# A change to a kernel

A Trainium2 kernel in raw Bass. Each change is traced through the code before it is run; then its result is given, and at the end why.

## The inputs

From the reference program:

~~~python
D_MODEL = 1024
BATCH = 1
SEQ = 512
DEPTH = 2
N_MIXERS = 4
NORM_EPS = 1e-6
NEG_INF = -1e30
D_FF = 2816
RET_HEADS = 4
RET_DK = D_MODEL // RET_HEADS
RET_DV = 2 * RET_DK
RET_CHUNK = 128
ROPE_BASE = 10000.0
NSA_HEADS = 16
NSA_GROUPS = 4
NSA_HPG = NSA_HEADS // NSA_GROUPS
NSA_DH = D_MODEL // NSA_HEADS
NSA_CMP_LEN = 32
NSA_CMP_STRIDE = 16
NSA_CMP_HID = 4 * NSA_DH
NSA_SEL_LEN = 64
NSA_N_SEL = 16
NSA_WINDOW = 512
NSA_Q_BLOCK = 32
NSA_FORCE_BONUS = 1e4
SSD_D_INNER = 2 * D_MODEL
SSD_HEADDIM = 64
SSD_HEADS = SSD_D_INNER // SSD_HEADDIM
SSD_GROUPS = 4
SSD_HPG = SSD_HEADS // SSD_GROUPS
SSD_STATE = 128
SSD_CONV = 4
SSD_CONV_DIM = SSD_D_INNER + 2 * SSD_GROUPS * SSD_STATE
SSD_CHUNK = 256
DIL_PATTERN = ((128, 1), (512, 4), (2048, 16))
DIL_HEADS = 8
DIL_DH = D_MODEL // DIL_HEADS
DIL_Q_BLOCK = 128
kernel_name = "hybrid_interleaved_retnet_nsa_ssd_dilated"
~~~

The reference program's inputs, by name, type and shape:

~~~text
x: float32 [1, 512, 1024]
norm_ffn1: float32 [2, 1024]
ffn1_w_in: float32 [2, 1024, 5632]
ffn1_w_out: float32 [2, 2816, 1024]
norm_mix: float32 [2, 1024]
norm_ffn2: float32 [2, 1024]
ffn2_w_in: float32 [2, 1024, 5632]
ffn2_w_out: float32 [2, 2816, 1024]
norm_final: float32 [1024]
ret_w_in: float32 [1, 1024, 6144]
ret_gn_gain: float32 [1, 2048]
ret_w_out: float32 [1, 2048, 1024]
nsa_w_in: float32 [1, 1024, 2608]
nsa_cmp_pos: float32 [1, 2, 32, 64]
nsa_cmp_w1: float32 [1, 2, 2048, 256]
nsa_cmp_w2: float32 [1, 2, 256, 64]
nsa_w_out: float32 [1, 1024, 1024]
ssd_w_in: float32 [0, 1024, 5152]
ssd_conv_w: float32 [0, 4, 3072]
ssd_conv_b: float32 [0, 3072]
ssd_dt_bias: float32 [0, 32]
ssd_a_log: float32 [0, 32]
ssd_d: float32 [0, 32]
ssd_norm: float32 [0, 2048]
ssd_w_out: float32 [0, 2048, 1024]
dil_w_in: float32 [0, 1024, 9216]
dil_w_out: float32 [0, 1024, 1024]
~~~

## The kernel

This version passes the check below. Parts that the changes do not touch are left out, as marked.

~~~python
from contextlib import ExitStack
import numpy as np
import concourse.bass as bass
import concourse.mybir as mybir
F32 = mybir.dt.float32
F32R = mybir.dt.float32r
BF16 = mybir.dt.bfloat16
ACT = mybir.ActivationFunctionType
ALU = mybir.AluOpType
AX_X = mybir.AxisListType.X
ds = bass.ds
P = 128
SEQ = 512
# ... lines 14 to 16 left out
TOK_TILES = SEQ // P
D_TILES = D_MODEL // P
UNIT = 2048
PAIR = 2 * P
FF_PAIRS = D_FF // PAIR
RET_HEADS = 4
RET_DK = D_MODEL // RET_HEADS
RET_DV = 2 * RET_DK
RET_E_TILES = RET_DV // P
RET_K0 = RET_HEADS * RET_DK
RET_V0 = 2 * RET_K0
RET_G0 = RET_V0 + RET_HEADS * RET_DV
# ... lines 29 to 35 left out
N_GATES = 3 * NSA_HEADS
# ... lines 37 to 45 left out
NEG_RAW = -1e30 / NSA_SCALE
SEL_LEN, N_SEL, WINDOW = 64, 16, 512
# ... lines 48 to 54 stand in the diff
N_PHASES = len(PHASE_USES)
FFN_NO = {0: 0, 2: 1, 3: 2, 5: 3}
RET_PHASE, NSA_PHASE = 1, 4
USES0 = [[sum(u[s] for u in PHASE_USES[:ph]) for s in range(3)] for ph in range(N_PHASES)]
OUT0 = [sum(PHASE_OUT[:ph]) for ph in range(N_PHASES + 1)]
OUT_READY0 = [n // D_TILES * (D_TILES - 1) for n in OUT0]
ROW_NORM = [0, 16, 32, 8, 24, 40, 48]
ROW_GN = 56
ROW_POS = 72
N_ROWS = ROW_POS + 2 * CMP_K_TILES
ITEMS = [(pair, ib, par) for pair in range(2) for ib in range(TOK_TILES) for par in range(2)]
N_ITEMS = len(ITEMS)
LATE_ITEMS = 4
BATCHES = [(pair, ib, pars) for pair in range(2) for ib in range(TOK_TILES)
           for pars in (((0, 1),) if ib < 2 else ((0,), (1,)))]
BATCH_OF = [next(b for b, (pair, ib, pars) in enumerate(BATCHES) if (pair, ib) == (i[0], i[1]) and i[2] in pars)
# ... lines 71 to 74 left out
MID_SQUARES = RET_HEADS * RET_E_TILES
WORK = 9472
V_WORDS = TOK_TILES * 2 * NSA_HKV
# ... lines 78 to 83 stand in the diff
    return m + (RET_HEADS if m > RET_PHASE else 0)
def sums_before(m):
    return (D_TILES - 1) * m + ((RET_E_TILES - 1) * RET_HEADS if m > RET_PHASE else 0)
def width(ib):
    return (ib + 1) * P
def build(nc, t):
# ... lines 90 to 94 left out
    with ctx:
        staged = [sb(f"staged{s}", [P, UNIT]) for s in range(3)]
        w_hi_all = sb("w_hi", [P, 3, UNIT], F32R)
        w_lo_all = sb("w_lo", [P, 3, UNIT], F32R)
        w_hi = [w_hi_all[:, s, :] for s in range(3)]
        w_lo = [w_lo_all[:, s, :] for s in range(3)]
        h = sb("h", [P, D_TILES, SEQ])
        u_hi = sb("u_hi", [P, D_TILES, SEQ], F32R)
        u_lo = sb("u_lo", [P, D_TILES, SEQ], F32R)
# ... lines 104 to 120 left out
        cols = sb("cols", [P, N_ROWS])
# ... lines 122 to 150 left out
        decay = area("ret", RET_HEADS * SEQ)
# ... lines 152 to 198 left out
        bank = [banks2[b // 2][:, b % 2, :] for b in range(8)]
        loaded = [sem(f"loaded{s}") for s in range(3)]
        split_hi = [sem(f"split_hi{s}") for s in range(3)]
        split_lo = [sem(f"split_lo{s}") for s in range(3)]
        unit_used = [sem(f"unit_used{s}") for s in range(3)]
# ... lines 204 to 216 left out
        h_added = sem("h_added")
# ... lines 218 to 225 left out
        u_ready = sem("u_ready")
# ... lines 227 to 250 left out
        out_scaled = sem("out_scaled")
# ... lines 252 to 263 left out
        ckv_ready = sem("ckv_ready")
# ... lines 265 to 274 left out
        v_all_ready = sem("v_all_ready")
# ... lines 276 to 314 left out
        def _(sp):
            def load(slot, use, pieces):
                if not isinstance(use, int) or use > 0:
                    sp.wait_ge(split_lo[slot], use)
                for dst, src in pieces:
                    sp.dma_start(dst, src).then_inc(loaded[slot], 16)
# ... lines 321 to 338 left out
            def load_nsa(g, s):
# ... lines 340 to 343 left out
                load(2, s[2] + g, [(out_view(staged[2][:]), nsa_w_out[:, ds(g * 2, 2), :])])
# ... lines 345 to 357 left out
            load(0, 0, [(in_view(staged[0][:]), ffn_w_in[0][:, :, 0:PAIR])])
            load(1, 0, [(in_view(staged[1][:]), ffn_w_in[0][:, :, D_FF:D_FF + PAIR])])
# ... lines 360 to 366 left out
            with sp.Fori(1, FF_PAIRS) as j:
# ... lines 368 to 370 left out
            sp.dma_start(decay, t["c_decay"]).then_inc(ret_loaded, 16)
            with sp.Fori(0, RET_HEADS) as hd:
                load_ret(hd)
            with sp.Fori(0, FF_PAIRS) as j:
                load_ffn(2, j)
            with sp.Fori(0, FF_PAIRS) as j:
                load_ffn(3, j)
            s = USES0[NSA_PHASE]
            for c in range(2):
                load(c, s[c], [(in_view(staged[c][:]),
                                nsa_w_in[:, :, NSA_KV0 + c * NSA_HKV:NSA_KV0 + (c + 1) * NSA_HKV])])
            load(2, s[2], [(staged[2][:, 0:D_TILES * N_GATES].rearrange("p (k c) -> p k c", k=D_TILES),
# ... lines 383 to 389 stand in the diff
                load_nsa(g, [n + first for n, first in zip(s, NSA_FIRST)])
            load_ffn(5, 0, KEY_PIECES)
            with sp.Fori(1, FF_PAIRS) as j:
                load_ffn(5, j)
            for n in range(2 * TOK_TILES):
                half, a = n // TOK_TILES, n % TOK_TILES
                sp.wait_ge(y_copied[a % 2], 2 * half + a // 2 + 1)
                sp.dma_start(t["out"][0, a * P:(a + 1) * P, half * SEQ:(half + 1) * SEQ],
                             x_tok[:, a, half * SEQ:(half + 1) * SEQ]).then_inc(stored, 16)
            sp.wait_ge(stored, 16 * 2 * TOK_TILES)
        def loaded_value(slot, use, group=None):
            if slot == 1 and group is not None:
                return (USES0[NSA_PHASE][1] + NSA_FIRST[1]) * 16 + (group + 1) * (16 * KEY_PIECES)
            return use * 16 + 16
        def item_scores(n):
            pair, ib, par = ITEMS[n]
            at = par * width(ib) if len(BATCHES[BATCH_OF[n]][2]) == 2 else 0
            return banks2[BATCH_OF[n] % 2][:, :, at:at + width(ib)]
        @block.tensor
        def _(pe):
            def products(out, l_hi, l_lo, r_hi, r_lo, first, last):
                pe.matmul(out, l_hi, r_hi, start=first, stop=False)
                pe.matmul(out, l_hi, r_lo, start=False, stop=False)
                return pe.matmul(out, l_lo, r_hi, start=False, stop=last)
            def project_pair(slot, banks, ready, need_u=None, between=None):
                hi, lo = in_view(w_hi[slot]), in_view(w_lo[slot])
                for i, b in enumerate(banks):
                    for k in range(D_TILES):
                        if need_u is not None and i == 0:
                            pe.wait_ge(u_ready, need_u + k + 1)
                        m = products(b, hi[:, k, i * P:(i + 1) * P], lo[:, k, i * P:(i + 1) * P],
                                     u_hi[:, k, :], u_lo[:, k, :], k == 0, k == D_TILES - 1)
# ... lines 422 to 425 left out
                m.then_inc(unit_used[slot], 1)
# ... lines 427 to 441 left out
            def ffn_a(ph, j, need_u=None):
                pe.wait_ge(split_lo[0], USES0[ph][0] + j + 1)
# ... lines 444 to 446 left out
            def ffn_b(ph, j, between=None):
                pe.wait_ge(split_lo[1], USES0[ph][1] + j + 1)
# ... lines 449 to 451 left out
            def out_tiles(tiles, ks):
                hi, lo = out_view(w_hi[2]), out_view(w_lo[2])
                for d, b in tiles:
# ... lines 455 to 457 left out
                    if ks[-1] == 1:
                        m.then_inc(out_ready if d < D_TILES - 1 else unit_used[2], 1)
            def ffn_out(ph, i, last=False):
                f = 2 * FF_PAIRS * FFN_NO[ph]
                before = OUT0[ph] + D_TILES + i * D_TILES
                pe.wait_ge(split_lo[2], USES0[ph][2] + i + 1)
# ... lines 464 to 484 left out
            def retention_head(hd, first=False):
                s = USES0[RET_PHASE]
                pe.wait_ge(split_lo[0], s[0] + hd * 3 + 1)
                if not first:
                    pe.wait_ge(out_scaled, hd * 8 - 2)
                project_pair(0, bank[0:2], qk_ready, need_u=D_TILES * RET_PHASE if first else None)
                pe.wait_ge(split_lo[1], s[1] + hd * 3 + 1)
                if first:
                    norm_sums(RET_PHASE)
                else:
                    pe.wait_ge(out_scaled, hd * 8)
                project_pair(1, bank[2:4], qk_ready, between=(lambda: norm_spread(RET_PHASE)) if first else None)
                if first:
                    pe.wait_ge(rstd_copied, RET_PHASE + 1)
                for n, slot, use in ((0, 2, s[2] + hd * 2), (1, 0, s[0] + hd * 3 + 1)):
                    hi, lo = v_view(w_hi[slot]), v_view(w_lo[slot])
                    pe.wait_ge(split_lo[slot], use + 1)
# ... lines 502 to 508 left out
                    m.then_inc(unit_used[slot], 1)
# ... lines 510 to 516 left out
                for n, slot, use in ((0, 1, s[1] + hd * 3 + 1), (1, 2, s[2] + hd * 2 + 1)):
                    pe.wait_ge(split_lo[slot], use + 1)
# ... lines 519 to 528 left out
                def out(n, tiles):
                    hi, lo = out_view(w_hi[n]), out_view(w_lo[n])
                    for d in tiles:
# ... lines 532 to 535 left out
                        if d == D_TILES - 1:
                            m.then_inc(unit_used[n], 1)
                        elif n == 1:
                            m.then_inc(out_ready, 1)
                pe.wait_ge(split_lo[0], s[0] + hd * 3 + 3)
# ... lines 541 to 546 left out
                pe.wait_ge(split_lo[1], s[1] + hd * 3 + 3)
# ... lines 548 to 553 left out
            def compression():
                s = USES0[NSA_PHASE]
                pe.wait_ge(split_lo[0], s[0] + 1)
                project_pair(0, bank[0:2], ct_ready, need_u=D_TILES * NSA_PHASE)
                norm_sums(NSA_PHASE)
                hi = w_hi[2][:, 0:D_TILES * N_GATES].rearrange("p (k c) -> p k c", k=D_TILES)
                lo = w_lo[2][:, 0:D_TILES * N_GATES].rearrange("p (k c) -> p k c", k=D_TILES)
                pe.wait_ge(split_lo[2], s[2] + 1)
                for k in range(D_TILES):
                    m = products(bank[7][0:N_GATES, :], hi[:, k, :], lo[:, k, :], u_hi[:, k, :], u_lo[:, k, :],
                                 k == 0, k == D_TILES - 1)
                m.then_inc(unit_used[2], 1)
                def after_first():
                    norm_spread(NSA_PHASE)
                    pe.wait_ge(gates_copied, 1)
                    for a in range(TOK_TILES):
                        m = pe.transpose(bank[7][:, a * N_GATES:(a + 1) * N_GATES],
                                         gates_fm[0:N_GATES, a * P:(a + 1) * P], ident[0:N_GATES, 0:N_GATES])
# ... lines 572 to 595 stand in the diff
                    pe.wait_ge(cx_split, 2 * c + half + 1)
                    pe.wait_ge(split_lo[slot], s[slot] + use + 1)
                    for k in range(D_TILES):
                        kk = half * D_TILES + k
                        m = products(bank[4 + c][0:N_WIN, 0:CMP_HID], c_xhi[:, kk, :], c_xlo[:, kk, :], hi[:, k, :],
                                     lo[:, k, :], kk == 0, kk == CMP_K_TILES - 1)
                    m.then_inc(unit_used[slot], 1)
                def turn_hidden(c):
                    pe.wait_ge(chid_silu, c + 1)
                    if c == 1:
                        pe.wait_ge(chid_copied, 1)
                    for m2 in range(2):
# ... lines 608 to 619 stand in the diff
                    m = pe.matmul(bank[7][:, 0:N_WIN], c_w2[:, 0, m2, :], c_hid[:, m2, :], start=m2 == 0, stop=m2 == 1)
                m.then_inc(ckv_ready, 1)
# ... lines 622 to 629 left out
                m.then_inc(ckv_ready, 1)
            def nsa_group(g):
                s = USES0[NSA_PHASE]
                before = OUT0[NSA_PHASE] + D_TILES + g * D_TILES
                hi, lo = key_view(w_hi[1]), key_view(w_lo[1])
                pe.wait_ge(split_lo[1], s[1] + g + (NSA_FIRST[1] + 1))
                pe.wait_ge(v_all_set, TOK_TILES)
                pe.wait_ge(h_added, before - 3)
                for k in range(D_TILES):
                    m = products(bank[0], hi[:, k, :], lo[:, k, :], u_hi[:, k, :], u_lo[:, k, :],
                                 k == 0, k == D_TILES - 1)
                m.then_inc(unit_used[1], 1)
                pe.wait_ge(split_lo[0], s[0] + g + (NSA_FIRST[0] + 1))
# ... lines 643 to 647 left out
                for n in range(8):
# ... lines 649 to 651 left out
                    m = products(bank[4][:, n * 2 * CMP_PAD:(n + 1) * 2 * CMP_PAD].rearrange("p (a n) -> p a n", a=2),
# ... lines 653 to 655 left out
                def scores(b):
# ... lines 657 to 659 left out
                    elif b > 1:
                        last = batch_end(BATCH_OF.index(b - 2))
                        pe.wait_ge(s_exp, g * (2 * N_ITEMS) + 2 * (last + 1))
# ... lines 663 to 671 left out
                def turn(n):
                    pair, ib, par = ITEMS[n]
                    for br in range(2):
                        pe.wait_ge(p_ready, g * (2 * N_ITEMS) + (2 * n + br + 1))
                        if n >= 1:
                            pe.wait_ge(pt_copied[br], g * N_ITEMS + n)
# ... lines 678 to 681 left out
                def values(n):
                    pair, ib, par = ITEMS[n]
                    o = bank[6 + pair][par * NSA_DH:(par + 1) * NSA_DH, ib * P:(ib + 1) * P]
                    for br in range(2):
                        pe.wait_ge(pt_copied[br], g * N_ITEMS + (n + 1))
# ... lines 687 to 701 left out
                for n in range(N_ITEMS + 1):
                    if n < N_ITEMS and n == batch_end(n) and BATCH_OF[n] + 2 < len(BATCHES):
                        scores(BATCH_OF[n] + 2)
# ... lines 705 to 713 left out
                    if n == N_ITEMS // 2 + 1:
# ... lines 715 to 721 left out
                    if n < N_ITEMS:
                        turn(n)
                pe.wait_ge(split_lo[2], s[2] + g + (NSA_FIRST[2] + 1))
# ... lines 725 to 734 left out
            for a in range(TOK_TILES):
                pe.wait_ge(x_loaded[a], 16)
                for d in range(D_TILES):
                    if a == 0 and d == D_TILES - 1:
                        pe.wait_ge(cols_ready, 1)
                    m = pe.transpose(bank[d][:, a * P:(a + 1) * P], x_tok[:, a, d * P:(d + 1) * P], ident[:])
                    if a == TOK_TILES - 1:
# ... lines 742 to 749 stand in the diff
            with pe.Fori(0, NSA_GROUPS) as g:
                nsa_group(g)
# ... lines 752 to 767 left out
        def _(act):
            def split(slot, use, value=None):
                act.wait_ge(loaded[slot], loaded_value(slot, use) if value is None else value)
                if not isinstance(use, int) or use > 0:
                    act.wait_ge(unit_used[slot], use)
                act.activation(w_hi[slot], staged[slot][:], ACT.Copy).then_inc(split_hi[slot], 1)
# ... lines 774 to 782 left out
            def norm_copy(m):
                copy_rstd(norms_before(m), bank[5], rstd_b)
            def norm(m):
                last = m == N_PHASES
                for d in range(D_TILES):
                    gain = cols[:, ROW_NORM[m] + d:ROW_NORM[m] + d + 1]
                    act.wait_ge(h_added, OUT0[m] + d + 1)
                    if d == 0:
                        act.wait_ge(cols_ready, 1)
                    act.activation(y[:, d, :] if last else u_hi[:, d, :], h[:, d, :], ACT.Copy, scale=gain)\
                       .then_inc(y_ready if last else u_hi_ready, 1)
                    if d >= 3:
                        act.wait_ge(sq_summed, sums_before(m) + d - 2)
                    act.activation(sq_sum[:] if d == 0 else sq[:, d % 2, :], h[:, d, :], ACT.Square)\
                       .then_inc(squared, 1)
            def ffn_pair(ph, j, more=True, first=False):
                s, no = USES0[ph], FF_PAIRS * FFN_NO[ph]
                later = ph == N_PHASES - 1
                if first:
                    norm_root(ph)
                    split(0, s[0] + j + 1)
                    norm_copy(ph)
                for i in range(2):
                    act.wait_ge(a_scaled, 2 * no + 1 + i + j * 2)
                    if ph > 0 or not first:
                        act.wait_ge(silu_r_ready, 2 * no - 1 + i + j * 2)
                    act.activation(silu_a[:, i, :], a_scaled_t[:, i, :], ACT.Silu).then_inc(silu_ready, 1)
                if more and not first:
# ... lines 811 to 815 left out
                if more:
                    split(1, s[1] + j + 1, value=(s[1] + 2) * 16 + j * 16 + 16 * (KEY_PIECES - 1) * (NSA_GROUPS + 1) if later else None)
            def ffn(ph):
                ffn_pair(ph, 0, first=True)
                last = ph == N_PHASES - 1
                with act.Fori(1, FF_PAIRS - (1 if last else 0)) as j:
# ... lines 822 to 828 stand in the diff
                        act.wait_ge(rotated, hd * 4 + (2 * n + i + 1))
                        act.activation(r_hi[n][:, i, :], r_g[:, 2 * i, :], ACT.Copy).then_inc(rot_hi, 1)
                split(2, s[2] + hd * 2)
                if first:
                    norm_root(RET_PHASE)
                split(0, s[0] + hd * 3 + 1)
                if first:
                    norm_copy(RET_PHASE)
                rotated_hi(0)
                split(1, s[1] + hd * 3 + 1)
                rotated_hi(1)
                split(2, s[2] + hd * 2 + 1)
                for a in range(TOK_TILES):
                    if a < TOK_TILES - 1:
                        act.wait_ge(v_ready, hd * 3 + a + 1)
                    else:
                        act.wait_ge(unit_used[0], s[0] + hd * 3 + 2)
                    if first and a == 0:
                        act.wait_ge(rstd_ready, RET_PHASE + 1)
                    act.activation(r_v[:, a, :], bank[4 + a], ACT.Copy, scale=rstd[:, a:a + 1]).then_inc(v_copied, 1)
                split(0, s[0] + hd * 3 + 2)
                for e in range(RET_E_TILES):
                    act.wait_ge(g_scaled, hd * 4 + e + 1)
                    act.activation(r_g[:, e, :], r_g[:, e, :], ACT.Silu).then_inc(silu_g_ready, 1)
                    if e == 1:
                        split(1, s[1] + hd * 3 + 2)
                for e in range(RET_E_TILES + 1):
                    if e < RET_E_TILES:
                        act.wait_ge(o_ready, hd * 4 + e + 1)
                        if e == 3:
                            act.wait_ge(sq_summed, 2 * (D_TILES - 1) + 1 + hd * 3)
                        act.activation(sq_sum[:] if e == 0 else sq[:, e % 2, :], bank[e], ACT.Square)\
                           .then_inc(squared, 1)
                    if e >= 1:
                        act.wait_ge(gated, hd * 4 + e)
                        act.activation(mid_hi[:, e - 1, :], r_g[:, e - 1, :], ACT.Copy).then_inc(z_hi_ready, 1)
# ... lines 865 to 870 stand in the diff
                def windows_hi(c, half):
# ... lines 872 to 891 stand in the diff
                    act.activation(gates[:, a, :], bank[7][:, a * N_GATES:(a + 1) * N_GATES], ACT.Sigmoid,
                                   scale=rstd[:, a:a + 1]).then_inc(gates_set, 1)
# ... lines 894 to 919 stand in the diff
                act.wait_ge(gk_scaled, g + 1)
                act.wait_ge(halves_zeroed, 5)
# ... lines 922 to 925 left out
                split(1, s[1] + g + (NSA_FIRST[1] + 1), value=loaded_value(1, None, group=g + 1))
# ... lines 927 to 932 left out
                def turned(n):
                    pair, ib, par = ITEMS[n]
                    act.wait_ge(pt_ready, g * (2 * N_ITEMS) + (2 * n + 1))
                    if n >= 2:
                        act.wait_ge(pv_done, g * N_ITEMS + (n - 1))
                    act.activation(n_pt[:, n % 2, 0, 0:width(ib)], bank[4][:, 0:width(ib)], ACT.Copy)\
                       .then_inc(pt_copied[0], 1)
                def exponents(n):
                    pair, ib, par = ITEMS[n]
                    act.wait_ge(s_biased, g * len(BATCHES) + (BATCH_OF[n] + 1))
                    if n >= 3:
                        act.wait_ge(pt_ready, g * (2 * N_ITEMS) + 2 * (n - 2))
                    for br in range(2):
                        c = slice(n % 4 * 2 + br, n % 4 * 2 + br + 1)
                        act.activation(n_p[:, n % 3, br, 0:width(ib)], item_scores(n)[:, br, :], ACT.Exp,
                                       bias=s_bias[:, c], scale=NSA_SCALE, accum_out=s_den[:, c]).then_inc(s_exp, 1)
                def o_hi(i):
                    act.wait_ge(pv_done, g * N_ITEMS + (i + 1) * (N_ITEMS // 2))
# ... lines 951 to 953 left out
                for n in range(N_ITEMS):
                    if n + 2 < N_ITEMS:
# ... lines 956 to 960 left out
                    if n == 1:
                        split(0, s[0] + g + (NSA_FIRST[0] + 1))
                    if n == N_ITEMS // 2 + 2:
# ... lines 964 to 967 left out
            norm(0)
# ... lines 969 to 977 stand in the diff
            norm(4)
            compression()
            with act.Fori(0, NSA_GROUPS) as g:
                nsa_group(g)
            norm(5)
            ffn(5)
            norm(6)
            root(norms_before(N_PHASES), bank[7], std, D_MODEL)
            act.wait_ge(rstd_ready, norms_before(N_PHASES) + 1)
            for half in range(2):
                for a in range(0, TOK_TILES, 2):
                    act.wait_ge(y_turned, half * TOK_TILES + a + 1)
                    act.activation(x_tok[:, a, half * SEQ:(half + 1) * SEQ], bank[4 * half + a], ACT.Copy,
                                   scale=rstd[:, a:a + 1]).then_inc(y_copied[0], 1)
        @block.vector
        def _(dve):
            def split(slot, use, words=UNIT):
                dve.wait_ge(split_hi[slot], use + 1)
                dve.tensor_tensor(w_lo[slot], staged[slot][:], w_hi[slot].bitcast(F32), ALU.subtract)\
                   .then_inc(split_lo[slot], 1)
# ... lines 998 to 1000 left out
            def low(m, d):
                dve.wait_ge(u_hi_ready, D_TILES * m + d + 1)
                dve.scalar_tensor_tensor(out=u_lo[:, d, :], in0=h[:, d, :],
                                         scalar=cols[:, ROW_NORM[m] + d:ROW_NORM[m] + d + 1],
                                         in1=u_hi[:, d, :].bitcast(F32), op0=ALU.mult, op1=ALU.subtract)\
                   .then_inc(u_ready, 1)
            def add_out(ph, group, bank_of, slot, use, scale, final=False):
                for d in range(D_TILES):
                    if d < D_TILES - 1:
                        dve.wait_ge(out_ready, OUT_READY0[ph] + d + 1 + group * (D_TILES - 1))
                    else:
                        dve.wait_ge(unit_used[slot], use + 1)
                    dve.wait_ge(h_added, OUT0[ph] + d + 1 + group * D_TILES)
# ... lines 1014 to 1019 left out
            def ffn_pair(ph, j, more=True, first=False):
                s, no = USES0[ph], FF_PAIRS * FFN_NO[ph]
                if first:
# ... lines 1023 to 1025 left out
                for i in range(2):
                    if i == 0:
                        dve.wait_ge(a_ready, no + j + 1)
                    else:
                        dve.wait_ge(unit_used[0], s[0] + j + 1)
                    if ph > 0 or not first:
                        dve.wait_ge(silu_ready, 2 * no - 1 + i + j * 2)
                    dve.tensor_tensor(a_scaled_t[:, i, :], bank[i], rstd_b[:], ALU.mult).then_inc(a_scaled, 1)
                if not first:
# ... lines 1035 to 1038 left out
                if ph > 0 or not first:
                    dve.wait_ge(mid_ready, 2 * no + j * 2)
                for i in range(2):
# ... lines 1042 to 1044 left out
                    else:
                        dve.wait_ge(unit_used[1], s[1] + j + 1)
# ... lines 1047 to 1052 left out
            def ffn_out(ph, i, final=False):
                add_out(ph, i, lambda d: 4 + d % 4, 2, USES0[ph][2] + i, 0.5, final)
            def ffn(ph):
                ffn_pair(ph, 0, first=True)
                last = ph == N_PHASES - 1
                with dve.Fori(1, FF_PAIRS - (1 if last else 0)) as j:
                    ffn_pair(ph, j)
# ... lines 1060 to 1066 stand in the diff
                    dve.wait_ge(qk_ready, hd * 2 + n + 1)
                    dve.wait_ge(unit_used[n], s[n] + hd * 3 + 1)
                    dve.wait_ge(tables_scaled, 2)
                    if n == 0:
                        if not first:
# ... lines 1072 to 1084 left out
                if first:
                    invert(norms_before(RET_PHASE), std, rstd)
# ... lines 1087 to 1090 left out
                split(2, s[2] + hd * 2 + 1)
                for jb in range(TOK_TILES):
# ... lines 1093 to 1099 stand in the diff
                    if e % 2 == 0:
                        dve.wait_ge(g_ready, hd * 2 + (e // 2 + 1))
                    elif e == 1:
                        dve.wait_ge(unit_used[1], s[1] + hd * 3 + 2)
                    else:
                        dve.wait_ge(unit_used[2], s[2] + hd * 2 + 2)
# ... lines 1106 to 1108 left out
                for e in range(RET_E_TILES + 1):
                    if e < RET_E_TILES:
                        gain = ROW_GN + e
# ... lines 1112 to 1118 stand in the diff
                        dve.tensor_tensor(mid_lo[:, e - 1, :], r_g[:, e - 1, :], mid_hi[:, e - 1, :].bitcast(F32),
                                          ALU.subtract).then_inc(z_ready, 1)
                invert(hd + 2, std_g, rstd_g)
                def scaled(d):
                    if d < D_TILES - 1:
                        dve.wait_ge(out_ready, OUT_READY0[RET_PHASE] + d + 1 + hd * (D_TILES - 1))
                    else:
                        dve.wait_ge(unit_used[1], s[1] + hd * 3 + 3)
                    if not first or d >= 2:
                        dve.wait_ge(h_added, OUT0[RET_PHASE] + D_TILES + (d - 1) + hd * D_TILES)
                    dve.tensor_tensor(r_out[:, d % 2, :], bank[RET_OUT_BANK[d]], rstd_gb[:], ALU.mult)\
                       .then_inc(out_scaled, 1)
                dve.wait_ge(rstd_copied, hd + 3)
                scaled(0)
                for d in range(D_TILES):
                    if d + 1 < D_TILES:
                        scaled(d + 1)
                    if d == 2:
                        split(0, s[0] + hd * 3 + 3)
# ... lines 1138 to 1143 stand in the diff
                def windows(c):
                    if c == 1:
                        dve.wait_ge(cx_added, CMP_K_TILES)
                    for g in range(NSA_GROUPS):
                        if g == 0:
                            dve.wait_ge(ct_ready, c + 1)
                        elif g == 2:
                            dve.wait_ge(unit_used[c], s[c] + 1)
# ... lines 1152 to 1159 left out
                    for kk in range(CMP_K_TILES):
                        col = ROW_POS + c * CMP_K_TILES + kk
                        dve.tensor_scalar(c_x[:, kk, :].rearrange("p (g n) -> p g n", g=NSA_GROUPS),
                                          c_t[:, :, 2 * kk:2 * kk + CMP_STRIDE * (N_CMP - 1) + 1:CMP_STRIDE],
                                          cols[:, col:col + 1], None, ALU.add).then_inc(cx_added, 1)
                def windows_lo(c, half):
                    rows = slice(half * D_TILES, (half + 1) * D_TILES)
                    dve.wait_ge(cx_hi, 2 * c + half + 1)
                    dve.wait_ge(cx_added, CMP_K_TILES * c + D_TILES * (half + 1))
                    dve.tensor_tensor(c_xlo[:, rows, :], c_x[:, rows, :], c_xhi[:, rows, :].bitcast(F32), ALU.subtract)\
                       .then_inc(cx_split, 1)
                def hidden_copied(c):
                    dve.wait_ge(chid_turned, c + 1)
                    if c == 1:
                        dve.wait_ge(ckv_ready, 1)
                    dve.tensor_copy(c_hid[:], bank[6][:, 0:2 * N_WIN].rearrange("p (a n) -> p a n", a=2))\
                       .then_inc(chid_copied, 1)
                split(2, s[2])
                invert(norms_before(NSA_PHASE), std, rstd)
                split(0, s[0] + 1)
                split(2, s[2] + 1)
                dve.wait_ge(rstd_copied, norms_before(NSA_PHASE) + 1)
                windows(0)
                windows_lo(0, 0)
# ... lines 1184 to 1196 stand in the diff
                                  c_khi[:, :, 0:N_CMP].bitcast(F32), ALU.subtract).then_inc(ckv_copied, 1)
                hidden_copied(1)
                dve.wait_ge(ckv_ready, 2)
# ... lines 1200 to 1206 stand in the diff
                dve.wait_ge(const_derived, 3)
                dve.wait_ge(ckv_copied, 2)
                dve.wait_ge(gates_set, 4)
                for of, to in ((c_khi, c_kghi), (c_klo, c_kglo)):
                    for par in range(2):
                        r = slice(par * NSA_DH, (par + 1) * NSA_DH)
                        dve.tensor_copy(to[r, par, :], of[r, ds(g, 1), :].rearrange("p a n -> p (a n)"))\
                           .then_inc(group_set, 1)
                for ib in range(TOK_TILES):
                    dve.tensor_copy(c_vg[ib * CMP_PAD:(ib + 1) * CMP_PAD, ib, :],
                                    c_v[:, ds(g, 1), :].rearrange("p a n -> p (a n)")).then_inc(group_set, 1)
                dve.wait_ge(v_all_set, TOK_TILES)
                dve.tensor_copy(n_v.rearrange("p a b d -> p (a b) d"),
                                v_all[:, :, :, ds(g * NSA_DH, NSA_DH)].rearrange("p a b d -> p (a b) d"))\
                   .then_inc(group_set, 1)
                for br in range(3):
                    dve.tensor_copy(gate_g[:, br, :].rearrange("p (b a i) -> p b a i", b=2, a=2),
                                    gates[:, :, ds(g * NSA_HPG + br * NSA_HEADS, NSA_HPG)]
                                    .rearrange("p i (a b) -> p b a i", b=2)).then_inc(group_set, 1)
                dve.wait_ge(unit_used[1], s[1] + g + (NSA_FIRST[1] + 1))
                dve.tensor_tensor(n_kf32, bank[0], rstd_b[:], ALU.mult).then_inc(gk_scaled, 1)
                split(2, s[2] + g + NSA_FIRST[2])
                dve.wait_ge(gk_hi, g * 4 + 4)
                for n in range(2):
                    r = slice(n * NSA_DH, (n + 1) * NSA_DH)
# ... lines 1232 to 1234 left out
                for n in range(2):
                    r, other = slice(n * NSA_DH, (n + 1) * NSA_DH), slice((1 - n) * NSA_DH, (2 - n) * NSA_DH)
                    dve.tensor_copy(n_klo[other, n, 1 - n, :], n_klo[r, n, n, :]).then_inc(gk_split, 1)
                for i in range(2):
                    if i == 0:
                        dve.wait_ge(gq_ready, g + 1)
                    else:
                        dve.wait_ge(unit_used[0], s[0] + g + (NSA_FIRST[0] + 1))
# ... lines 1243 to 1265 left out
                def largest(b):
                    pair, ib, pars = BATCHES[b]
                    n = BATCH_OF.index(b)
                    c = slice(n % 4 * 2, (n % 4 + len(pars)) * 2)
                    dve.wait_ge(s_ready, g * (2 * N_ITEMS) + 2 * (batch_end(n) + 1))
                    dve.reduce_max(s_max[:, c].rearrange("p (a b) -> p a b", b=2),
                                   banks2[b % 2][:, :, 0:len(pars) * width(ib)]
                                   .rearrange("p b (a n) -> p a b n", a=len(pars)), AX_X).then_inc(s_maxed, 1)
                    dve.wait_ge(s_maxed, g * len(BATCHES) + (b + 1))
                    dve.tensor_scalar(s_bias[:, c], s_max[:, c], -NSA_SCALE, None, ALU.mult).then_inc(s_biased, 1)
                def weigh(n):
# ... lines 1277 to 1279 left out
                    dve.wait_ge(s_exp, g * (2 * N_ITEMS) + 2 * (n + 1))
                    dve.reciprocal(s_rden[:, c:c + 2], s_den[:, c:c + 2]).then_inc(s_recip, 1)
                    dve.wait_ge(s_recip, g * N_ITEMS + (n + 1))
# ... lines 1283 to 1286 left out
                def turned(n):
                    pair, ib, par = ITEMS[n]
                    dve.wait_ge(pt_ready, g * (2 * N_ITEMS) + 2 * (n + 1))
                    if n >= 2:
                        dve.wait_ge(pv_done, g * N_ITEMS + (n - 1))
# ... lines 1292 to 1309 left out
                    dve.wait_ge(cs_steps, steps + 11)
                    dve.tensor_tensor(c_p, c_p, over_keys(c_fac), ALU.mult).then_inc(cs_steps, 1)
# ... lines 1312 to 1321 stand in the diff
                    if n == 2:
                        split(0, s[0] + g + (NSA_FIRST[0] + 1))
                    if n == N_ITEMS // 2 + 3:
                        o_lo(0)
                o_lo(1)
                add_out(NSA_PHASE, g, lambda d: d % 4, 2, s[2] + g + NSA_FIRST[2], 1.0)
            dve.wait_ge(rows_turned, 1)
            dve.tensor_copy(cols[:], bank[7][:, 0:N_ROWS]).then_inc(cols_ready, 1)
            dve.wait_ge(cols_ready, 1)
            for d in range(D_TILES):
# ... lines 1332 to 1335 left out
                else:
                    low(0, d - 1)
            low(0, D_TILES - 1)
            split(1, 0)
            dve.wait_ge(const_loaded, 16 * 6)
            dve.tensor_copy(ident_bf[:], ident[:]).then_inc(const_derived, 1)
            dve.tensor_copy(causal_neg_bf[:], causal_neg[:]).then_inc(const_derived, 1)
# ... lines 1343 to 1352 stand in the diff
            with dve.Fori(0, NSA_GROUPS) as g:
                nsa_group(g)
            for d in range(D_TILES):
                low(5, d)
# ... lines 1357 to 1359 left out
            for half in range(2):
                for a in range(1, TOK_TILES, 2):
                    dve.wait_ge(y_turned, half * TOK_TILES + a + 1)
                    dve.tensor_scalar(x_tok[:, a, half * SEQ:(half + 1) * SEQ], bank[4 * half + a], rstd[:, a:a + 1],
                                      None, ALU.mult).then_inc(y_copied[1], 1)
        @block.gpsimd
        def _(pool):
# ... lines 1367 to 1372 left out
            def norm(m):
                sum_tiles(squares_before(m), sums_before(m), D_TILES)
            def ffn_pair(ph, j):
                no = FF_PAIRS * FFN_NO[ph]
                for i in range(2):
                    pool.wait_ge(silu_ready, 2 * no + 1 + i + j * 2)
                    if ph > 0 or not isinstance(j, int):
                        pool.wait_ge(hid_ready, 2 * no - 1 + i + j * 2)
                    pool.tensor_tensor(silu_r[:, i, :], silu_a[:, i, :], rstd_b[:], ALU.mult).then_inc(silu_r_ready, 1)
            def ffn(ph):
                norm(ph)
                pool.wait_ge(rstd_copied, norms_before(ph) + 1)
                ffn_pair(ph, 0)
                with pool.Fori(1, FF_PAIRS) as j:
# ... lines 1387 to 1393 left out
            norm(RET_PHASE)
            pool.wait_ge(ret_loaded, 48)
            pool.wait_ge(rstd_copied, norms_before(RET_PHASE) + 1)
            pool.tensor_tensor(cos_t, cos_t, rstd_b[:], ALU.mult).then_inc(tables_scaled, 1)
            pool.tensor_tensor(sin_t, sin_t, rstd_b[:], ALU.mult).then_inc(tables_scaled, 1)
            with pool.Fori(0, RET_HEADS) as hd:
                sum_tiles(2 * D_TILES + hd * RET_E_TILES, 2 * (D_TILES - 1) + hd * (RET_E_TILES - 1), RET_E_TILES)
# ... lines 1401 to 1407 stand in the diff
            ffn(5)
            norm(N_PHASES)
# ... lines 1410 to 1412 left out
def shape_constants():
    half = RET_DK // 2
    inv = np.float32(10000.0) ** (-np.arange(half, dtype=np.float32) / np.float32(half))
    ang = inv.astype(np.float32)[:, None] * np.arange(SEQ, dtype=np.float32)[None, :]
    log_gamma = np.log1p(-np.exp2(-5.0 - np.arange(RET_HEADS, dtype=np.float64)))
    rel = np.arange(SEQ)[None, :] - np.arange(P)[:, None]
    decay = np.where(rel >= 0, np.exp(np.maximum(rel, 0) * log_gamma[:, None, None]), 0.0) * RET_DK ** -0.5
# ... lines 1420 to 1423 left out
    return {
# ... lines 1425 to 1427 left out
        "c_decay": np.ascontiguousarray(decay.transpose(1, 0, 2).reshape(P, RET_HEADS * SEQ), dtype=np.float32),
# ... lines 1429 to 1443 left out
~~~

## The check

Each version is built for the chip and then run in the instruction-level simulator with its race detector on. The run must end, and the outputs must be finite and agree with the reference within bounds. A version can fail by a data race, a semaphore race, a deadlock, NaN or inf, wrong values, a read of memory that it has not written, or a refusal by the build. The simulator fills memory that was never written with NaN and refuses most reads of bytes that still belong to an earlier tile.

## Change 1, to the kernel above

~~~diff
--- before.py
+++ after.py
@@ -48,7 +48,7 @@
 assert SEQ // SEL_LEN <= N_SEL and SEQ <= WINDOW
 FFN_USES = (FF_PAIRS,) * 3
 RET_USES = (3 * RET_HEADS, 3 * RET_HEADS, 2 * RET_HEADS)
-NSA_FIRST = (4, 3, 2)
+NSA_FIRST = (3, 4, 2)
 NSA_USES = tuple(n + NSA_GROUPS for n in NSA_FIRST)
 PHASE_USES = [FFN_USES, RET_USES, FFN_USES, FFN_USES, NSA_USES, FFN_USES]
 PHASE_OUT = [D_TILES * n for n in (FF_PAIRS, RET_HEADS, FF_PAIRS, FF_PAIRS, NSA_GROUPS, FF_PAIRS)]
@@ -78,6 +78,8 @@
 PARTS = 8320
 def batch_end(n):
     return max(i for i in range(N_ITEMS) if BATCH_OF[i] == BATCH_OF[n])
+def part(start, n):
+    return slice(start, start + n) if isinstance(start, int) else ds(start, n)
 def squares_before(m):
     return D_TILES * m + (MID_SQUARES if m > RET_PHASE else 0)
 def norms_before(m):
@@ -383,7 +385,7 @@
                             nsa_w_in[:, :, NSA_GATE0:NSA_GATE0 + N_GATES])])
             for n, slot in enumerate((0, 2)):
                 load(slot, s[slot] + 1, [(in_view(staged[slot][:]), nsa_w_in[:, :, NSA_KV0 + (3 + 2 * n) * NSA_HKV:NSA_KV0 + (4 + 2 * n) * NSA_HKV])])
-            for slot, use, c, half in ((1, 1, 0, 0), (0, 2, 0, 1), (1, 2, 1, 0), (0, 3, 1, 1)):
+            for slot, use, c, half in ((1, 1, 0, 0), (0, 2, 1, 1), (1, 2, 0, 1), (1, 3, 1, 0)):
                 load(slot, s[slot] + use, [(in_view(staged[slot][:]),
                                             tiled(t["nsa_cmp_w1"][0, c])[:, D_TILES * half:D_TILES * (half + 1), :])])
             with sp.Fori(0, NSA_GROUPS) as g:
@@ -572,24 +574,25 @@
                     m.then_inc(gates_turned, 1)
                 pe.wait_ge(split_lo[1], s[1] + 1)
                 project_pair(1, bank[2:4], ct_ready, between=after_first)
-                hi, lo = ([v[:, 0:3:2, k * PAIR:(k + 1) * PAIR] for k in range(D_TILES)] for v in (w_hi_all, w_lo_all))
-                pe.wait_ge(split_lo[0], s[0] + 2)
-                pe.wait_ge(split_lo[2], s[2] + 2)
-                for a in range(TOK_TILES):
+                hi_2, lo_2 = ([v[:, 0:3:2, k * PAIR:(k + 1) * PAIR] for k in range(D_TILES)] for v in (w_hi_all, w_lo_all))
+                def all_values(a):
+                    if a == 0:
+                        pe.wait_ge(split_lo[0], s[0] + 2)
+                        pe.wait_ge(split_lo[2], s[2] + 2)
                     if a % 2 == 0:
                         pe.wait_ge(ct_copied, 8 * (a // 2 + 1))
                     out = bank[a].rearrange("p (b c) -> p b c", b=2)
                     tokens = slice(a * P, (a + 1) * P)
                     for k in range(D_TILES - 1):
-                        products(out, u_hi[:, k, tokens], u_lo[:, k, tokens], hi[k], lo[k], k == 0, False)
+                        products(out, u_hi[:, k, tokens], u_lo[:, k, tokens], hi_2[k], lo_2[k], k == 0, False)
                     k = D_TILES - 1
-                    pe.matmul(out, u_hi[:, k, tokens], hi[k], start=False, stop=False)
-                    pe.matmul(out, u_hi[:, k, tokens], lo[k], start=False, stop=False)
+                    pe.matmul(out, u_hi[:, k, tokens], hi_2[k], start=False, stop=False)
+                    pe.matmul(out, u_hi[:, k, tokens], lo_2[k], start=False, stop=False)
                     if a < TOK_TILES - 1:
-                        pe.matmul(out, u_lo[:, k, tokens], hi[k], start=False, stop=True).then_inc(v_all_ready, 1)
+                        pe.matmul(out, u_lo[:, k, tokens], hi_2[k], start=False, stop=True).then_inc(v_all_ready, 1)
                     else:
                         for b, slot in ((1, 2), (0, 0)):
-                            pe.matmul(out[:, b, :], u_lo[:, k, tokens], hi[k][:, b, :], start=False, stop=b == 0)\
+                            pe.matmul(out[:, b, :], u_lo[:, k, tokens], hi_2[k][:, b, :], start=False, stop=b == 0)\
                               .then_inc(unit_used[slot], 1)
                 def hidden(c, half, slot, use):
                     hi, lo = in_view(w_hi[slot]), in_view(w_lo[slot])
@@ -608,12 +611,16 @@
                         m = pe.transpose(bank[6][:, m2 * N_WIN:(m2 + 1) * N_WIN],
                                          c_hid_tok[0:N_WIN, m2 * P:(m2 + 1) * P], ident[0:N_WIN, 0:N_WIN])
                     m.then_inc(chid_turned, 1)
+                all_values(0)
+                all_values(1)
                 pe.wait_ge(rstd_copied, norms_before(NSA_PHASE) + 1)
                 hidden(0, 0, 1, 1)
-                hidden(0, 1, 0, 2)
-                hidden(1, 0, 1, 2)
+                all_values(2)
+                hidden(0, 1, 1, 2)
+                all_values(3)
+                hidden(1, 0, 1, 3)
                 turn_hidden(0)
-                hidden(1, 1, 0, 3)
+                hidden(1, 1, 0, 2)
                 pe.wait_ge(gates_set, 4)
                 pe.wait_ge(chid_copied, 1)
                 for m2 in range(2):
@@ -742,8 +749,10 @@
                         m.then_inc(x_turned, 1)
             ffn(0)
             retention_head(0, first=True)
-            with pe.Fori(1, RET_HEADS) as hd:
+            with pe.Fori(1, RET_HEADS - 1) as hd:
                 retention_head(hd)
+            retention_head(RET_HEADS - 1)
+            pe.wait_ge(out_scaled, RET_HEADS * 8 - 2)
             ffn(2)
             ffn(3)
             compression()
@@ -822,7 +831,7 @@
                     ffn_pair(ph, j)
                 if last:
                     ffn_pair(ph, FF_PAIRS - 1, more=False)
-            def retention_head(hd, first=False):
+            def retention_head(hd, first=False, last=False):
                 s = USES0[RET_PHASE]
                 def rotated_hi(n):
                     for i in range(2):
@@ -865,6 +874,8 @@
                 root(hd + 2, bank[3], std_g, RET_DV)
                 copy_rstd(hd + 2, bank[3], rstd_gb)
                 split(0, s[0] + hd * 3 + 3)
+                if last:
+                    norm(RET_PHASE + 1)
                 split(1, s[1] + hd * 3 + 3)
             def compression():
                 s = USES0[NSA_PHASE]
@@ -872,20 +883,20 @@
                     rows = slice(half * D_TILES, (half + 1) * D_TILES)
                     act.wait_ge(cx_added, CMP_K_TILES * c + D_TILES * (half + 1))
                     if c == 1:
-                        act.wait_ge(unit_used[1 - half], s[1 - half] + 2 + half)
+                        act.wait_ge(unit_used[1], s[1] + 2 + half)
                     act.activation(c_xhi[:, rows, :], c_x[:, rows, :], ACT.Copy).then_inc(cx_hi, 1)
                 def silu_hidden(c):
-                    act.wait_ge(unit_used[0], s[0] + 3 + c)
+                    act.wait_ge(unit_used[1 - c], s[1 - c] + 3)
                     if c == 1:
                         act.wait_ge(chid_turned, 1)
                     act.activation(c_hid_tok[0:N_WIN, :], bank[4 + c][0:N_WIN, 0:CMP_HID], ACT.Silu).then_inc(chid_silu, 1)
                 split(2, s[2])
                 norm_root(NSA_PHASE)
                 split(0, s[0] + 1)
-                norm_copy(NSA_PHASE)
                 act.wait_ge(unit_used[2], s[2] + 1)
                 act.activation(gates_fm[0:N_GATES, :], bank[7][0:N_GATES, :], ACT.Copy).then_inc(gates_copied, 1)
                 split(2, s[2] + 1)
+                norm_copy(NSA_PHASE)
                 act.wait_ge(gates_turned, 1)
                 act.wait_ge(rstd_ready, norms_before(NSA_PHASE) + 1)
                 for a in range(TOK_TILES):
@@ -894,26 +905,30 @@
                 windows_hi(0, 0)
                 windows_hi(0, 1)
                 split(1, s[1] + 1)
-                for a in range(TOK_TILES):
+                def copy_values(a):
                     if a < TOK_TILES - 1:
                         act.wait_ge(v_all_ready, a + 1)
                     else:
                         act.wait_ge(unit_used[0], s[0] + 2)
                     act.activation(v_all[:, a, :, :], bank[a].rearrange("p (b c) -> p b c", b=2), ACT.Copy,
                                    scale=rstd[:, a:a + 1]).then_inc(v_all_set, 1)
+                copy_values(0)
+                copy_values(1)
+                split(1, s[1] + 2)
+                windows_hi(1, 0)
+                copy_values(2)
+                split(1, s[1] + 3)
+                windows_hi(1, 1)
+                silu_hidden(0)
+                copy_values(3)
                 split(0, s[0] + 2)
-                windows_hi(1, 0)
-                split(1, s[1] + 2)
-                silu_hidden(0)
-                windows_hi(1, 1)
-                split(0, s[0] + 3)
-                split(1, s[1] + 3, value=loaded_value(1, None, group=0))
+                split(1, s[1] + 4, value=loaded_value(1, None, group=0))
                 act.wait_ge(const_set, 5)
                 act.wait_ge(ckv_ready, 1)
                 act.activation(c_khi[:, :, 0:N_CMP], bank[7][:, 0:N_WIN].rearrange("p (g n) -> p g n", g=NSA_GROUPS),
                                ACT.Copy).then_inc(ck_hi, 1)
                 silu_hidden(1)
-                split(0, s[0] + 4)
+                split(0, s[0] + 3)
             def nsa_group(g):
                 s = USES0[NSA_PHASE]
                 split(2, s[2] + g + NSA_FIRST[2])
@@ -969,9 +984,9 @@
             ffn(0)
             norm(1)
             retention_head(0, first=True)
-            with act.Fori(1, RET_HEADS) as hd:
+            with act.Fori(1, RET_HEADS - 1) as hd:
                 retention_head(hd)
-            norm(2)
+            retention_head(RET_HEADS - 1, last=True)
             ffn(2)
             norm(3)
             ffn(3)
@@ -1060,7 +1075,7 @@
                 if last:
                     ffn_pair(ph, FF_PAIRS - 1, more=False)
                 ffn_out(ph, FF_PAIRS - 1, final=not last)
-            def retention_head(hd, first=False):
+            def retention_head(hd, first=False, last=False):
                 s = USES0[RET_PHASE]
                 def rotate(n, x):
                     prods = ((0, x[0], cos_t), (1, x[1], sin_t), (2, x[0], sin_t), (3, x[1], cos_t))
@@ -1093,7 +1108,7 @@
                     n = SEQ - jb * P
                     dve.wait_ge(scores_ready, hd * 4 + jb + 1)
                     dve.tensor_tensor(r_p[:, r_p_at[jb]:r_p_at[jb] + n], bank[jb][:, 0:n],
-                                      decay[:, 0:n] if first else decay[:, ds(hd * SEQ, n)],
+                                      decay[:, part(hd * SEQ, n)],
                                       ALU.mult).then_inc(decayed, 1)
                 split(0, s[0] + hd * 3 + 2)
                 for e in range(RET_E_TILES):
@@ -1112,7 +1127,7 @@
                         dve.wait_ge(silu_g_ready, hd * 4 + e + 1)
                         dve.wait_ge(squared, 2 * D_TILES + e + 1 + hd * RET_E_TILES)
                         dve.scalar_tensor_tensor(out=r_g[:, e, :], in0=bank[e],
-                                                 scalar=cols[:, gain:gain + 1] if first else cols[:, ds(hd * 4 + gain, 1)],
+                                                 scalar=cols[:, part(hd * 4 + gain, 1)],
                                                  in1=r_g[:, e, :], op0=ALU.mult, op1=ALU.mult).then_inc(gated, 1)
                     if e >= 1:
                         dve.wait_ge(z_hi_ready, hd * 4 + e)
@@ -1138,6 +1153,10 @@
                     dve.wait_ge(out_scaled, d + 1 + hd * D_TILES)
                     dve.wait_ge(h_added, OUT0[RET_PHASE] + d + 1 + hd * D_TILES)
                     dve.tensor_tensor(h[:, d, :], h[:, d, :], r_out[:, d % 2, :], ALU.add).then_inc(h_added, 1)
+                    if last and d >= 1:
+                        low(RET_PHASE + 1, d - 1)
+                if last:
+                    low(RET_PHASE + 1, D_TILES - 1)
                 split(1, s[1] + hd * 3 + 3)
             def compression():
                 s = USES0[NSA_PHASE]
@@ -1184,13 +1203,13 @@
                 windows_lo(0, 1)
                 split(1, s[1] + 1)
                 windows(1)
+                split(1, s[1] + 2)
+                windows_lo(1, 0)
+                split(1, s[1] + 3)
+                windows_lo(1, 1)
+                hidden_copied(0)
                 split(0, s[0] + 2)
-                windows_lo(1, 0)
-                split(1, s[1] + 2)
-                hidden_copied(0)
-                windows_lo(1, 1)
-                split(0, s[0] + 3)
-                split(1, s[1] + 3)
+                split(1, s[1] + 4)
                 dve.wait_ge(const_set, 5)
                 dve.wait_ge(ck_hi, 1)
                 dve.tensor_tensor(c_klo[:, :, 0:N_CMP], bank[7][:, 0:N_WIN].rearrange("p (g n) -> p g n", g=NSA_GROUPS),
@@ -1200,7 +1219,7 @@
                 dve.tensor_copy(c_v[0:N_CMP, :, :],
                                 bank[7][0:N_CMP, 0:NSA_GROUPS * NSA_DH].rearrange("p (g d) -> p g d", g=NSA_GROUPS))\
                    .then_inc(ckv_copied, 1)
-                split(0, s[0] + 4)
+                split(0, s[0] + 3)
             def nsa_group(g):
                 s = USES0[NSA_PHASE]
                 dve.wait_ge(halves_zeroed, 5)
@@ -1312,10 +1331,10 @@
                 largest(0)
                 weigh(0)
                 for n in range(N_ITEMS):
+                    if n + 2 < N_ITEMS and BATCH_OF[n + 2] > BATCH_OF[n + 1]:
+                        largest(BATCH_OF[n + 2])
                     if n + 1 < N_ITEMS:
                         weigh(n + 1)
-                    if n + 2 < N_ITEMS and BATCH_OF[n + 2] > BATCH_OF[n + 1]:
-                        largest(BATCH_OF[n + 2])
                     if n == 0:
                         compressed_weights()
                     turned(n)
@@ -1343,10 +1362,9 @@
             dve.tensor_scalar(cmp_neg[:], cmp_mask[:], -1.0, -NEG_RAW, ALU.add, ALU.mult).then_inc(const_derived, 1)
             ffn(0)
             retention_head(0, first=True)
-            with dve.Fori(1, RET_HEADS) as hd:
+            with dve.Fori(1, RET_HEADS - 1) as hd:
                 retention_head(hd)
-            for d in range(D_TILES):
-                low(2, d)
+            retention_head(RET_HEADS - 1, last=True)
             ffn(2)
             ffn(3)
             compression()
@@ -1401,7 +1419,7 @@
             ffn(2)
             ffn(3)
             norm(NSA_PHASE)
-            pool.wait_ge(ckv_ready, 2)
+            pool.wait_ge(unit_used[0], USES0[NSA_PHASE][0] + 3)
             for zeroed in (n_khi, n_klo, c_kghi, c_kglo):
                 pool.memset(zeroed.bitcast(F32), 0.0).then_inc(halves_zeroed, 1)
             pool.memset(c_vg, 0.0).then_inc(halves_zeroed, 1)
~~~

### Trace

1. Hunks in order.
- `NSA_FIRST` goes from (4,3,2) to (3,4,2). This moves use offsets on slots 0 and 1.
- `part` is new.
- SP loads of `nsa_cmp_w1` become (1,1:c0h0), (0,2:c1h1), (1,2:c0h1), (1,3:c1h0).
- PE compression: `all_values(a)` on banks 0-3 is interleaved with `hidden` on banks 4 and 5.
- PE retention: `Fori(1,3)`, then head 3, then a wait on `out_scaled` 30.
- ACT: `norm(2)` moves inside the last head. The compression splits, windows, silu and `norm_copy` are reordered.
- DVE: `part` slices, `low(2,·)` inside the last head's adds, compression reordered, `largest` before `weigh`.
- Pool: the wait before the memsets becomes `unit_used[0]`.

2. Use numbering. Let s0, s1, s2 be the NSA bases. Slot 0 has uses 0 (KV), 1 (values), 2 (`hidden(1,1,0,2)`), which is 3. Slot 1 has 0 (KV), 1, 2, 3, which is 4. Groups then start at s0+3 and s1+4. `split(0, s[0] + 3)` and `split(1, s[1] + 4, ...)` on ACT and DVE match these. `loaded_value(1,None,group=0)` is (s1+4)*16+16*KEY_PIECES, which counts four single-piece uses plus one group. PE's group waits are s0+g+4 and s1+g+5. At g=3, ACT's loop splits use s0+7 and s1+8, which are the first `ffn(5)` uses. The counts agree.

3. Do the weights match the halves? Slot 1 use 1 is c0 h0, read by `hidden(0, 0, 1, 1)`. Use 2 is c0 h1, read by `hidden(0, 1, 1, 2)`. Use 3 is c1 h0, read by `hidden(1, 0, 1, 3)`. Slot 0 use 2 is c1 h1, read by `hidden(1, 1, 0, 2)`. All match.

4. Could the compression queues deadlock?
- PE: after `project_pair(1)`, `all_values(0)` needs split_lo[0] s0+2, split_lo[2] s2+2 and ct_copied 8. DVE performs both splits, then waits for `rstd_copied`, then runs `windows(0)`.
- ACT's `norm_copy` now follows `split(2,s2+1)`. That split needs loaded[2], whose load needs split_lo[2] s2+1, and DVE's first `split(2,s2)` gives it. PE's `norm_spread` precedes its `gates_copied` wait, and ACT posts `gates_copied` before `norm_copy`. No cycle.
- `hidden(0,0)` needs cx_split 1 and split_lo[1] s1+2. ACT does windows_hi(0,·), then split s1+1. DVE does windows_lo(0,·), then its split.
- `all_values(2)` needs ct_copied 16, from `windows(1)`, which DVE runs next.
- `hidden(0,1)` needs s1+3. ACT's split(s1+2) needs v_all_ready 2 and unit_used[1] s1+2, both already issued by PE. SP's load of that use needs split_lo[1] s1+2.
- `hidden(1,0)` needs cx_split 3 and s1+4. ACT posts cx_hi 3, copies value 2 and splits s1+3 once `hidden(0,1)` is done. DVE follows.
- `turn_hidden(0)` needs `silu_hidden(0)`, which ACT reaches after windows_hi(1,1). DVE then runs `hidden_copied(0)` and `split(0,s0+2)`, so `hidden(1,1)` runs. ACT's `copy_values(3)` needs s0+2, posted before `hidden(1,0)`.
- `split(1,s1+4)` needs unit s1+4 and the group load. SP's slot order in `load_nsa` is not printed, but each possible previous split (s0+3, s1+4, s2+2) comes earlier on DVE. It runs to the end.

5. Are `c_xhi` and `c_xlo` overwritten while PE reads them? Rows of half 0 are read by `hidden(0,0)`, which posts s1+2. Half 1 is read by `hidden(0,1)`, which posts s1+3. `act.wait_ge(unit_used[1], s[1] + 2 + half)` is exactly that. `windows_lo` waits for cx_hi 3 or 4, which comes after it. Covered.

6. `silu_hidden(c)`: c=0 waits unit_used[1] s1+3, the end of c0. c=1 waits unit_used[0] s0+3, the end of c1. Both are right. The accumulation in bank 4 stays open across `all_values(2)`, which writes bank 2. The Trainium skill's PSUM page gives `first_mm` a zero region of one bank, so that partial sum keeps its bits.

7. Banks 0-3 in `all_values`: ct_copied 8 precedes banks 0 and 1, and 16 precedes 2 and 3. The ACT copies wait for v_all_ready 1..3 and then s0+2, and PE's group waits `v_all_set` 4 before writing bank 0. Weights of slots 0 and 2 stay in place, since their next splits wait on unit_used posted in `all_values(3)`. Bank 5 is first rewritten after the `rstd_copied` wait. These close.

8. Last retention head. `part(3*512,n)` starts at 1536 and ends at 2048 at most, which is the width of `decay`. `part(12+gain,1)` reaches column 71 and rows from 72 are `ROW_POS`. A loop variable goes to `ds`, the integers 0 and 3 to `slice`. All good.

9. Does `norm(2)` inside head 3 overwrite `u_hi` too early? It waits h_added OUT0[2]+d+1. With 8 initial adds, that is tile d of the last head. Such an add follows out tiles on PE, which come after that head's projections. `low(2,d-1)` waits u_hi_ready, so `u_lo` is equally late.

10. Deadlock there? DVE at d=1 calls `low(2,0)`, needing ACT past `split(0,s0+12)` (retention's base), hence the end of PE's slot-0 output pass. DVE has then issued `scaled(0..2)`. The previous code already blocked on that same split at d=2, after `scaled(3)`. PE's printed waits in the output passes name split_lo, not out_scaled; lines 541-546 and 548-553 are left out. ACT's sq_summed waits are met by Pool, which is past its heads. SP's load for that split needs only the earlier split_lo[0]. No cycle appears in the printed lines.

11. PE now can start `ffn(2)` at u_ready 17, when output banks may still be read. `pe.wait_ge(out_scaled, RET_HEADS * 8 - 2)` waits for 30, the same condition a following head uses for `bank[0:2]`. Banks 2 and 3 come after `project_pair(0)`, whose u_ready 24 comes after all 32 scalings on DVE. No collision found.

12. `largest` before `weigh(n+1)`. At n=0, `largest(1)` covers items 2 and 3, `s_bias` columns 4-7, not yet used in this group; the previous group's items 14 and 15 used them last, and its `weigh(14)` and `weigh(15)` waited for their s_exp. At n=6, BATCH_OF[8]=6 covers items 8 and 9 and writes columns 0-3, those of items 4 and 5. `weigh(6)` already waited for s_exp through item 6, so ACT has read them. At n=13, `largest(11)` writes item 15's columns, last read for item 11. PE's `scores(11)` is issued at n=13, needing s_exp of item 13 (`weigh(13)` has waited on it) and turn(12), whose p_ready and `pt_copied[1]` DVE has served, and `pt_copied[0]` ACT. No cycle.

13. Pool memsets now start once `hidden(1,1)` ends, while `c_hid_tok`, `c_hid` and `c_w2` are still live. The large buffers `c_t`, `c_x`, `c_xhi`, `c_xlo` have been consumed by then: `c_t` and `c_x` since cx_split 4 precedes `hidden(1,1)`, `c_xhi` and `c_xlo` since `hidden(1,1)` is the last to read them. Whether `n_khi` or `c_vg` shares bytes with the small ones is in left-out lines 122-198. That stays open.

14. Weighing up. Counts, halves, banks and queue orders all close on printed lines. The riskiest new access is Pool's earlier memset, guarded by `pool.wait_ge(unit_used[0], USES0[NSA_PHASE][0] + 3)`, which suffices unless the small buffers alias. The early `ffn(2)` bank write is closed by the out_scaled 30 wait. The forecast is a pass, with a data race as the residual risk.

Verdict before the run: it passes the check (chance of passing: 82 in 100).

### Result

The version passed the check.

## Why change 1 passed

A near version failed with a data race:

~~~text
PsumBankConflict: PSUM bank conflict (core 0): DVE READ(banks0) and the earlier PE WRITE(banks0) both use PSUM bank 0, partitions 0-31, and nothing orders them: the earlier instruction is PE instruction #3362 and engine DVE is only synchronized with PE instructions through #3343.
Prior Instruction I-2177 :  PE Matmult wait:S[u_ready]>=17 out=[dt.float32@banks0_set:[[1024, 128], [1, 512]]] in=[dt.float32r@u_hi_set:[[4096, 128], [1, 512]], dt.float32r@w_hi_set:[[6144, 128], [1, 128]]] start_tensor_calc=True stop_tensor_calc=False tile_size=(128, 128) tile_position=(0, 0) 
[cut]
~~~

From that version to this one:

~~~diff
--- before.py
+++ after.py
@@ -753,4 +753,5 @@
                 retention_head(hd)
             retention_head(RET_HEADS - 1)
+            pe.wait_ge(out_scaled, RET_HEADS * 8 - 2)
             ffn(2)
             ffn(3)
~~~

The risky spot is the seam between the last retention head and `ffn(2)`. Before the change, DVE ran every `scaled(d)` and `h` add of that head before any `low(2,d)`. `u_ready` 17 therefore implied that the output banks had been read.

Now `low(RET_PHASE + 1, d - 1)` runs inside the add loop. `low(2,0)` comes at d = 1, when only `scaled(0)` to `scaled(2)` have been issued. PE can then pass `u_ready` 17 and overwrite a bank that `scaled` has yet to read.

The near version shows this: a PE Matmult with `wait:S[u_ready]>=17` writes `banks0`, and a DVE read of bank 0, partitions 0-31, is unordered with it. The DVE instruction is not named; it is likely a later `scaled(d)`, and which d stays open, since `RET_OUT_BANK` is not printed.

`pe.wait_ge(out_scaled, RET_HEADS * 8 - 2)` demands 30 of 32, the condition that looped heads use before `bank[0:2]`. For later banks, `project_pair(0)` needs `u_ready` 24, posted by `low(2,7)` after all 32 scalings.

The deciding rule, in the PSUM skill page and the message, is that two engines on one bank and quadrant must be ordered.

On a chip. No chip run of this version is shown, and a pass in the simulator leaves that open.

The trace in hindsight. The forecast was right. Step 11 decided it: `u_ready` 17 no longer implies that the output banks are read, and the wait for 30 restores that. Step 10 leaned on left-out lines 541-546 and step 4 on the unprinted order in `load_nsa`; for the simulator, the pass settles that neither hangs. Step 13 left open whether the earlier memsets alias small live buffers; the pass shows no race there. The cut message supports step 11 directly.

To carry over. When a producer's ready signal is moved inside a loop that still reads PSUM on the same engine, check each consumer that had relied on it to cover those reads, and find the explicit wait that replaces the lost order before the consumer's first write to those banks.
